# A change to a kernel

A Trainium2 kernel in Tile. Each change is traced through the code before it is run; then its result is given, and at the end why.

## The inputs

From the reference program:

~~~python
D_MODEL = 1024
BATCH = 1
SEQ = 2048
DEPTH = 2
N_MIXERS = 2
CONV_K = 4
EPS = 1e-6
M_INNER = 2 * D_MODEL
M_HEADS = 4
M_DV = M_INNER // M_HEADS
M_DK = M_DV // 2
M_CHUNK = 64
R_WIDTH = 3 * D_MODEL // 2
R_BLOCKS = 8
R_BS = R_WIDTH // R_BLOCKS
LRU_C = 8.0
N_A = (DEPTH + 1) // 2
N_B = DEPTH // 2
kernel_name = "hybrid_mlstm_rglru_trunk"
_drawn_inputs = setup_inputs
def setup_inputs(seed: int = 0) -> dict:
    key = jax.random.key(seed)
    ks = iter(jax.random.split(key, 32))
    nrm = lambda shape, scale: jax.random.normal(next(ks), shape, jnp.float32) * scale
    i_w = 3 * M_INNER + 2 * M_HEADS
    lam_u = jax.random.uniform(next(ks), (N_B, R_WIDTH), jnp.float32, 0.9, 0.999)
    sig = lam_u ** (1.0 / LRU_C)
    b_f = jnp.broadcast_to(jnp.linspace(3.0, 6.0, M_HEADS, dtype=jnp.float32), (N_A, M_HEADS))
    return {
        "x": nrm((BATCH, SEQ, D_MODEL), 1.0),
        "ln_g": 1.0 + nrm((DEPTH, D_MODEL), 0.05),
        "final_g": 1.0 + nrm((D_MODEL,), 0.05),
        "m_w_in": nrm((N_A, D_MODEL, i_w), D_MODEL ** -0.5),
        "m_conv_w": nrm((N_A, CONV_K, M_INNER), CONV_K ** -0.5),
        "m_conv_b": nrm((N_A, M_INNER), 0.02),
        "m_w_q": nrm((N_A, M_HEADS, M_DV, M_DK), M_DV ** -0.5),
        "m_w_k": nrm((N_A, M_HEADS, M_DV, M_DK), M_DV ** -0.5),
        "m_w_v": nrm((N_A, M_HEADS, M_DV, M_DV), M_DV ** -0.5),
        "m_b_i": nrm((N_A, M_HEADS), 0.1),
        "m_b_f": b_f + nrm((N_A, M_HEADS), 0.1),
        "m_norm_w": 1.0 + nrm((N_A, M_INNER), 0.05),
        "m_skip": 1.0 + nrm((N_A, M_INNER), 0.05),
        "m_w_out": nrm((N_A, M_INNER, D_MODEL), M_INNER ** -0.5),
        "r_w_in": nrm((N_B, D_MODEL, 2 * R_WIDTH), D_MODEL ** -0.5),
        "r_conv_w": nrm((N_B, CONV_K, R_WIDTH), CONV_K ** -0.5),
        "r_conv_b": nrm((N_B, R_WIDTH), 0.02),
        "r_w_a": nrm((N_B, R_BLOCKS, R_BS, R_BS), R_BS ** -0.5),
        "r_b_a": nrm((N_B, R_WIDTH), 0.02),
        "r_w_x": nrm((N_B, R_BLOCKS, R_BS, R_BS), R_BS ** -0.5),
        "r_b_x": nrm((N_B, R_WIDTH), 0.02),
        "r_lam": jnp.log(sig / (1.0 - sig)),
        "r_w_out": nrm((N_B, R_WIDTH, D_MODEL), R_WIDTH ** -0.5),
    }
def setup_inputs(seed=0):
    import zlib
    import numpy as np
    out = dict(_drawn_inputs(seed))
    spreads = {}
    factors = {'m_conv_b': 3.146,
     'm_b_i': 200.0,
     'm_skip': 3.378,
     'r_b_a': 52.608,
     'r_b_x': 23.994,
     'm_norm_w': 3.182}
    for name, (base, spread) in spreads.items():
        noise = np.random.default_rng([zlib.crc32(name.encode()), seed]).standard_normal(out[name].shape)
        drawn = base * np.exp(spread * noise) if base else spread * noise
        out[name] = __import__('jax').numpy.asarray(drawn.astype(out[name].dtype))
    for name, factor in factors.items():
        out[name] = (out[name] * factor).astype(out[name].dtype)
    return out
~~~

## The kernel

This version passes the check below. Parts that the changes do not touch are left out, as marked.

~~~python
from contextlib import ExitStack
import concourse.bass as bass
import concourse.tile as tile
from concourse import mybir
from concourse.masks import make_identity
F32 = mybir.dt.float32
F32R = mybir.dt.float32r
I32 = mybir.dt.int32
AF = mybir.ActivationFunctionType
ALU = mybir.AluOpType
PSUM = bass.MemoryType.PSUM
P = 128
T = 2048
DM = 1024
KD = DM // P
TB = 512
NTB = T // TB
NTC = T // P
H = 4
DV = 512
DK = 256
KV = DV // P
MI = H * DV
EPS = 1e-6
VEC = [("g0", 8), ("g1", 8), ("gf", 8), ("mcw", 64), ("mcb", 16), ("nw", 16), ("sk", 16),
       ("rcw", 48), ("rcb", 12), ("rba", 12), ("rbx", 12), ("lam", 12)]
VOFF = {}
_o = 0
for _n, _w in VEC:
    VOFF[_n] = _o
    _o += _w
NVEC = _o
class Slab:
    def __init__(self, K, ctx, gain, paired=False, banks=None):
        self.K, self.nc, self.gain, self.paired = K, K.nc, gain, paired
        self.other = {}
        self.wide = 512 if paired else 516
        if paired:
            self.ta = ctx.enter_context(K.tc.tile_pool(name="ta" + gain, bufs=1, reuse_waits="tile"))
        tc = K.tc
        self.tp = ctx.enter_context(tc.tile_pool(name="tp" + gain, bufs=1, reuse_waits="tile"))
        self.rg = ctx.enter_context(tc.tile_pool(name="rg" + gain, bufs=8, reuse_waits="tile"))
        self.pm = (banks or ctx).enter_context(tc.tile_pool(name="ps" + gain, bufs=8, space=PSUM, reuse_waits="tile"))
# ... lines 44 to 50 stand in the diff
                self.places[nm, j] = self.place(nm, j)
    def pair(self, nm, j, dtype=F32):
        return (self.ta if nm in ("t3", "u22", "t1") else self.tp).tile([P, 2 * TB], dtype, tag=f"{nm}{j}", name=f"{nm}{j}")
    def wk(self, name):
        return self.rg.tile([P, 516], F32, tag="wk", name=name, bufs=10)
    def wkr(self, name):
        return self.rg.tile([P, 516], F32R, tag="wk", name=name, bufs=10)
    def psum(self, name):
        return self.pm.tile([P, 512], F32, tag="mm", name=name)
    def slot(self, w=512):
        return self.rg.tile([P, 2 * self.wide], F32R, tag="s", name="s")[:, 0:2 * w]
    def raw(self):
        return self.rg.tile([P, self.wide], F32, tag="raw", name="raw", bufs=8)[:, 0:512]
    def rawr(self):
        return self.rg.tile([P, self.wide], F32R, tag="raw", name="raw", bufs=8)[:, 0:512]
    def raws(self, src, names):
        out = {}
        for nm in names:
            out[nm] = self.raw()
            self.nc.sync.dma_start(out[nm], src[:, ("11", "21", "22", "12").index(nm)])
        return out
    def split(self, t, keep=None):
        w = t.shape[1]
        both = self.slot(w)
        hi, lo = both[:, 0:w], both[:, w:2 * w]
        self.K.split_into(hi, lo, t, "a", "v")
        if keep is not None:
            self.nc.gpsimd.dma_start(keep, both.bitcast(F32))
        return hi, lo
    def kept(self, keep, w=512):
        both = self.slot(w)
        self.got = self.nc.sync.dma_start(both.bitcast(F32), keep)
        return both[:, 0:w], both[:, w:2 * w]
    def weights(self, src, keep, again, part=None):
        if part == "early":
            A = self.raws(src, ("11", "12"))
            return {nm: self.split(A[nm]) for nm in A}
        out = {}
        if again:
            A = self.raws(src, ("22",) if part else ("11", "12", "22"))
            for nm in ("11", "s2", "s3", "12", "s1", "22", "s4"):
                if nm[0] == "s":
                    out[nm] = self.kept(keep[int(nm[1]) - 1])
                elif nm in A:
                    out[nm] = self.split(A[nm])
            return out
        A = self.raws(src, ("21", "22", "11", "12") if part else ("11", "21", "22", "12"))
        def comb(a, b, op):
            t = self.rx.tile([P, 516], F32, tag="sum", name="sum", bufs=3)[:, 0:512]
            self.nc.vector.tensor_tensor(t, a, b, op=op)
            return t
        if part is None:
# ... lines 103 to 107 left out
        if part is None:
# ... lines 109 to 113 left out
    def invrms(self, acc):
        rc = self.rg.tile([P, 4], F32, tag="rc", name="rc", bufs=4)
        self.K.stats_sum(self.rg, self.pm, [acc], rc, "mm")
        return rc
    def rows(self, rc):
        pb = self.psum("rows")
        for c in range(4):
            self.nc.tensor.matmul(pb[:, c * P:(c + 1) * P], rc[:, c:c + 1].to_broadcast([P, P]), self.K.ident,
# ... lines 122 to 130 left out
    def take(self, nm, j):
        return self.places.pop((nm, j), None) or self.place(nm, j)
    def operand(self, nm, j, src, eng):
        hi, lo = (t[:, 0:TB] for t in self.take(nm, j))
        self.K.split_into(hi, lo, src, "a", eng)
        return hi, lo
    def scale(self, xs, rc, row=None, ks=range(KD)):
        pb = self.rows(rc) if rc is not None else row
        if row is not None and rc is not None:
            self.nc.scalar.copy(row, pb)
            pb = row
        for k in ks:
            self.nc.vector.scalar_tensor_tensor(xs[k], xs[k], self.K.v(self.gain, k), pb, op0=ALU.mult, op1=ALU.mult)
# ... lines 144 to 146 left out
    def temp(self, nm, x, j):
# ... lines 148 to 152 left out
        self.places.pop((nm, j), None)
# ... lines 154 to 160 left out
        eng.tensor_tensor(f, hi.bitcast(F32), lo.bitcast(F32), op=ALU.add)
    def backs(self, U):
        f1 = [self.temp("t1", "h", j) for j in range(4)]
        f2 = [self.temp("t4", "l", j) for j in range(4)]
        for j in range(4):
            self.back(f1[j], U, "u11", j, self.nc.vector)
            self.back(f2[j], U, "u21", j, self.nc.vector)
        return f1, f2
    def combos(self, U, xs, rc, fs, row=None, held=False):
        f1, f2 = fs
        v = self.nc.vector
        pb = self.rows(rc)
        if row is not None:
            self.nc.scalar.copy(row, pb)
            pb = row
        if held:
            us = [self.temp("t4", "l", j) for j in range(4)] + [self.temp("t1", "h", j) for j in range(4)]
        else:
            us = xs if row is not None else [self.x() for _ in range(KD)]
        for j in range(4):
            for k in (j, j + 4):
                v.scalar_tensor_tensor(us[k], xs[k], self.K.v(self.gain, k), pb, op0=ALU.mult, op1=ALU.mult)
            x12, x22 = us[j], us[j + 4]
            t = self.temp("t4", "h", j)
            v.tensor_tensor(t, x22, x12, op=ALU.subtract)
            U["t3", j] = self.operand("t3", j, t, "v")
            v.tensor_tensor(x12, x12, f1[j], op=ALU.subtract)
            v.tensor_tensor(f1[j], f1[j], t, op=ALU.add)
            U["t2", j] = self.operand("t2", j, f1[j], "v")
        for j in range(4):
            U["u22", j] = self.operand("u22", j, us[j + 4], "v")
            if held:
                us[j + 4] = f2[j]
            v.tensor_tensor(us[j + 4], f2[j], f1[j], op=ALU.subtract)
        for j in range(4):
            U["t1", j] = self.operand("t1", j, us[j], "v")
        for j in range(4):
            U["t4", j] = self.operand("t4", j, us[j + 4], "v")
    def product(self, ps, s, U, nm, first, last, resumed=None):
        hi, lo = s
        for j in range(4):
            js = slice(j * P, (j + 1) * P)
            self.K.mm3(ps, hi[:, js], lo[:, js], U[nm, j][0], U[nm, j][1], first and j == 0, last and j == 3,
                     not first if resumed is None else resumed)
    def early(self, n, weights, U, out, mid=()):
        p1, late = [], None
        for i in range(n + 1):
            if i < n:
                W = weights(i)
                a = self.psum("pa")
# ... lines 211 to 217 stand in the diff
            late = W, a
            if i < len(mid) and mid[i]:
                mid[i]()
        return p1
    def group(self, W, U, out, mid={}, p1=None):
        def add(dst, a, b):
            return self.nc.vector.tensor_tensor(dst, a, b, op=ALU.add)
        def also(nm):
            if nm in mid:
                mid[nm]()
        whole = p1 is None
        if whole:
            a = self.psum("pa")
            self.product(a, W["11"], U, "u11", True, True)
            p1 = self.wk("p1")[:, 0:TB]
            self.nc.scalar.copy(p1, a)
        b = self.psum("pb")
        self.product(b, W["s2"], U, "t2", True, True)
        u2 = self.wk("u2")[:, 0:TB]
        add(u2, b, p1)
        also("t2")
        c = self.psum("pc")
        self.product(c, W["s3"], U, "t3", True, True)
        u3 = p1
        add(u3, c, u2)
        if whole:
            self.product(a, W["12"], U, "u21", False, True)
            out(0, 0, lambda d: self.nc.scalar.copy(d, a))()
        also("u21")
        d = self.psum("pd")
        self.product(d, W["s1"], U, "t1", True, True)
        r = out(1, 1, lambda t: add(t, d, u3))
        also("t1")
        self.product(c, W["22"], U, "t4", False, True)
        out(1, 0, lambda t: add(t, c, u2))()
        r()
        also("t4")
        self.product(d, W["s4"], U, "u22", False, True)
        out(0, 1, lambda t: add(t, d, u2))()
class Trunk:
    def __init__(self, ctx, tc, vecs, gbias):
        self.tc = tc
        self.nc = nc = tc.nc
        cp = ctx.enter_context(tc.tile_pool(name="const", bufs=1))
        self.cp = cp
        self.tail = []
        self.vec = cp.tile([P, NVEC], F32, name="vec")
        nc.sync.dma_start(self.vec, vecs)
        self.gb = cp.tile([64, 2], F32, name="gb")
        nc.sync.dma_start(self.gb, gbias)
# ... lines 268 to 280 left out
    def decay_rates(self, part):
        nc = self.nc
        NT = 12
# ... lines 284 to 301 left out
    def mm3(self, out, sh, sl, mh, ml, first, last, resumed=False):
        mm = self.nc.tensor.matmul
        mm(out, sh, mh, start=first, stop=False, skip_group_check=resumed)
# ... lines 305 to 323 left out
    def phase_a1(self, xT, woq, wxz, wout, D):
        tc, nc = self.tc, self.nc
        with ExitStack() as ctx:
            S = Slab(self, ctx, "g0")
            tp, rg, pm = S.tp, S.rg, S.pm
            wk, psum = S.wk, S.psum
# ... lines 330 to 333 left out
            NE = 6
            first = [2 * m + 1 for m in range(NE)]
            middle = [("q", 0), ("s", 0), ("q", 1), ("s", 2), ("q", 2), ("s", 4), ("q", 3), ("s", 6)]
            middle += [("s", i) for i in (8, 10, 12, 14, 13, 15)]
            order = []
            for s in range(2):
                order += [(k, i, s) for k, i in [("early", i) for i in first[2 * s:]] + [("late", i) for i in first] + middle]
            ready = []
            def prefetch(n):
                while order and len(ready) < n + (order[0][0] == "early"):
                    kind, i, s = order.pop(0)
# ... lines 345 to 348 left out
            def stream(n=2, ahead=True):
                if not ahead:
                    prefetch(n)
                with tc.high_priority():
# ... lines 353 to 360 left out
                        A[nm, kk] = t = rg.tile([P, 516], F32, tag="raw", name="raw", bufs=8)
# ... lines 362 to 384 left out
                    s3.append(comb(rg.tile([P, 516], F32, tag="sum", name="sum", bufs=3), A["11", kk], A["21", kk],
                                   ALU.subtract))
# ... lines 387 to 395 left out
            def wout_blocks(k):
                A = {}
                for nm, kk, c in (("11", k, 0), ("21", k, 512), ("22", k + 8, 512), ("12", k + 8, 0)):
                    A[nm] = S.x()
                    self.order((S.got,), (nc.sync.dma_start(A[nm], wout[kk, :, c:c + 512]),))
# ... lines 401 to 417 left out
            def squares(xs, t1=False):
                acc = S.temp("t1", "l", 0) if t1 else wk("acc")[:, 0:TB]
                for k, x in enumerate(xs):
                    if k == 0:
                        nc.scalar.activation(acc, x, AF.Square)
                    else:
                        sq = S.temp("t1", "l", 1 + k % 3) if t1 else wk("sq")[:, 0:TB]
                        nc.scalar.activation(sq, x, AF.Square)
                        nc.vector.tensor_tensor(acc, acc, sq, op=ALU.add)
# ... lines 427 to 432 left out
            def o_group(W, h, s, U):
                def product(banks, w, nm, first):
                    for c in range(4):
                        cs = slice(c * P, (c + 1) * P)
                        for j in range(4):
# ... lines 438 to 440 left out
                            self.mm3(banks[c][:, 0:258], uh[:, cs], ul[:, cs], hi[:, ns], lo[:, ns],
                                     first and j == 0, j == 3, not first)
# ... lines 443 to 446 left out
                def store(t, half, n, c2):
                    c0 = n * 4 + c2 * 2
                    hh = 2 * h + half
                    nc.sync.dma_start(D["o"][c0:c0 + 2, :, hh * 256:(hh + 1) * 256].rearrange("c p n -> p c n"),
                                      t.rearrange("p (c n) -> p c n", c=2)[:, :, 0:256])
                def result(half, n, ps, base):
                    for c2 in range(2):
                        t = wk("os")
                        for c in (c2 * 2, c2 * 2 + 1):
                            d = pair([t, t], c)
                            j = h * 16 + n * 4 + c
                            w = 256 if half else 258
                            if base is None:
# ... lines 460 to 463 left out
                            if half == 0:
                                nc.vector.tensor_copy(G[:, :, j], src[:, 256:258])
                            nc.scalar.activation(d[:, 0:256], src[:, 0:256], AF.Sigmoid)
                        store(t, half, n, c2)
                a = banks("oa")
                product(a, W["11"], "u11", True)
                p1 = [wk("p1"), wk("p1")]
                for c in range(4):
                    nc.scalar.copy(pair(p1, c), a[c][:, 0:258])
# ... lines 473 to 476 left out
                for c in range(4):
                    nc.vector.tensor_tensor(pair(p1, c), pair(p1, c), b[c][:, 0:258], op=ALU.add)
                u2 = p1
                d = banks("oc")
                product(d, W["s3"], "t3", True)
                u3 = [wk("u3"), wk("u3")]
# ... lines 483 to 491 left out
            def xm_out(m2, s):
                prev = {}
                def out(mi, ni, put):
                    m = m2 * 2 + mi
                    n = s * 2 + ni
                    x = wk("xm")
                    put(x[:, 3:3 + TB])
                    def rest():
# ... lines 500 to 503 left out
                        xc = wk("xc")[:, 0:TB]
                        self.conv(xc, x, "mcw", "mcb", m)
                        nc.scalar.activation(xc, xc, AF.Silu)
                        nc.gpsimd.dma_start(D["xc"][m, :, bs], xc)
                    return rest
                return out
            def z_out(m2, s):
                def out(mi, ni, put):
                    z = wk("z")[:, 0:TB]
# ... lines 513 to 521 left out
            with tc.high_priority():
# ... lines 523 to 526 left out
            pb = S.rows(S.invrms(acc))
            U = {}
# ... lines 529 to 534 left out
            for s in range(2):
                t = []
                def stat():
                    t[:] = [S.invrms(acc1), (xs[0:4], xs[4:8])]
                def norm():
                    S.combos(U, x1, *t, held=True)
                p1 = S.early(NE, lambda j: ew[j] if j < 2 * s else stream(1, s), U, lambda j: out_of(first[j], s),
                             ([] if s else [None, None]) + [stat, norm])
                for j, i in enumerate(first):
                    S.group(stream(), U, out_of(i, s), p1=p1[j])
                gates = iter(())
                for j, (kind, i) in enumerate(middle):
# ... lines 547 to 551 left out
                    if kind == "q":
                        o_group(W, i, s, U)
                        if i == H - 1 and s == 1:
                            gates = self.gates(wk, pm, G, D)
                        continue
                    if s == 0 and j == 1:
                        lt = wk("lam")
# ... lines 559 to 566 left out
                    if s or j < len(middle) - 1:
                        n2 = {}
                        if s == 0 and j == len(middle) - 3:
                            rc = []
                            n2 = {"t2": lambda: rc.append(S.invrms(acc)), "t1": lambda: S.scale(xs, rc[0])}
# ... lines 572 to 574 left out
                    with tc.high_priority():
                        er = [S.raws(wxz[i], ("11", "12")) for i in first[0:2]]
# ... lines 577 to 584 left out
                    U = V
# ... lines 586 to 591 left out
    def gates(self, wk, psq, G, D):
# ... lines 593 to 595 left out
        def part(r, w):
            n = -(-w // P)
            if not free or free[0][1] + n > 4:
                free[:] = [(wk("gate"), 0)]
# ... lines 600 to 655 left out
    def split_into(self, hi, lo, src, hi_eng, lo_eng):
        nc = self.nc
        if hi_eng == "a":
            a = nc.scalar.copy(hi, src)
# ... lines 660 to 663 left out
    def order(self, first, then):
        for t in then:
            for f in first:
                if f.ins.engine == t.ins.engine:
                    self.tc.add_manual_dep(t.ins, f.ins.name, mybir.DependencyInfo(
                        mybir.DependencyClass.NoSync, mybir.DependencyReason.DATA), reason="order")
    def phase_a2(self, wq, wk, wv, rgate, rwout, D):
        tc, nc = self.tc, self.nc
        BL = 256
        NB = T // BL
        with ExitStack() as ctx:
            wp = ctx.enter_context(tc.tile_pool(name="w2", bufs=1, reuse_waits="tile"))
            xp = ctx.enter_context(tc.tile_pool(name="x2", bufs=1, reuse_waits="tile"))
            lp = ctx.enter_context(tc.tile_pool(name="l2", bufs=2, reuse_waits="tile"))
# ... lines 678 to 683 left out
            p1 = ctx.enter_context(tc.tile_pool(name="psS", bufs=1, space=PSUM, reuse_waits="tile"))
# ... lines 685 to 697 left out
            def head_weights(h, names):
                w = W.setdefault(h, {})
                for nm in names:
                    src = {"q": wq[h], "k": wk[h], "v0": wv[h, :, :, 0:256], "v1": wv[h, :, :, 256:512]}[nm]
# ... lines 702 to 715 left out
                    if h == 0 and nm[0] == "v":
                        self.order((self.kT,), a)
                    if nm in "qk":
                        if h == 0:
                            self.order(a, self.tail[-4:])
                        else:
                            self.order(self.valued, a)
            def later_weights():
# ... lines 724 to 727 left out
                for src, keep in parts:
                    n = src.shape[-1]
                    raw, hi = (wp.tile([P, KV * 256], F32, tag="wraw", name="wraw", bufs=2)[:, 0:n] for _ in range(2))
                    self.order(self.loaded, (nc.sync.dma_start(raw, src),))
                    yield
                    a, v = self.split_into(hi.bitcast(F32R), raw.bitcast(F32R), raw, "a", "v")
                    self.order(self.valued, (a, v))
# ... lines 735 to 737 left out
            def project(h, b):
# ... lines 739 to 749 left out
                def loads():
# ... lines 751 to 755 left out
                    xc = lp.tile([P, KV, BL], F32, tag="xc", name="xc")
                    nc.sync.dma_start(xc, D["xc"][hs, :, bs].rearrange("k p t -> p k t"))
# ... lines 758 to 764 left out
                    for nm, x in (("xc", xc), ("xm", xm)):
                        hi = xp.tile([P, KV, BL], F32R, tag=nm + "h", name=nm + "h")
                        lo = xp.tile([P, KV, BL], F32R, tag=nm + "l", name=nm + "l")
                        fi = (h, b, nm) == (0, 0, "xc")
                        a = self.split_into(hi, lo, x, "v" if fi else "a", "v")
                        if fi:
                            self.order(a, self.tail[-4:])
                        S[nm] = (hi, lo)
                    S["xcf"] = xc
                def qk():
# ... lines 775 to 778 left out
                    for c in range(2):
                        a = nc.scalar.activation(wgt[:, c], qb[:, c], AF.Exp, bias=self.gT[:, r0 + c:r0 + c + 1],
                                                 scale=-1.0)
                        if (h, b) == (0, 1):
                            self.order((self.kT,), (a,))
                    S["wgt"] = wgt
                    xh, xl = S["xc"]
                    for nm in ("q", "k"):
# ... lines 787 to 803 left out
                        else:
                            self.kT = nc.scalar.copy(t, ps)
# ... lines 806 to 836 left out
                def value(c):
# ... lines 838 to 845 left out
                    self.valued = (nc.scalar.copy(halves(vh[i]), p2),
# ... lines 847 to 850 left out
            def recur(h, b, c, S):
# ... lines 852 to 856 left out
                pn = p1.tile([P, 2, 512], F32, tag="n", name="n")
# ... lines 858 to 936 left out
            with tc.high_priority():
# ... lines 938 to 992 left out
    def phase_b1(self, xT, wout, rwin, D, outT, banks):
        tc, nc = self.tc, self.nc
        NG = 6
        with ExitStack() as ctx:
            S = Slab(self, ctx, "g1", True, banks)
            tp, rg, wk, psum = S.tp, S.rg, S.wk, S.psum
# ... lines 999 to 1001 left out
            order = [("w", (nm, k), s) for s in range(2) for _, nm in steps for k in range(8)]
            first = [NG + i for i in range(NG - 1)]
            order += [(kind, i, 0) for kind in ("early",) for i in first]
            alternate = []
            for i, g in enumerate(first):
                alternate += [("late", g), ("s", i)]
            alternate += [("s", NG - 1), ("s", 2 * NG - 1)]
            order += [(kind, i, 0) for kind, i in alternate]
            rest = [0, 1, 2, 3, 4, 5, 2 * NG - 1]
            order += [("early", i, 1) for i in first[2:]] + [("late", i, 1) for i in first] + [("s", i, 1) for i in rest]
            ready = []
            def stream(n=2):
                with tc.high_priority():
                    while order and len(ready) < n + (order[0][0] == "early"):
                        kind, i, s = order.pop(0)
# ... lines 1017 to 1029 left out
            def y_load(s, q, eng, js=range(4)):
                a, c = int(q[0]) - 1, int(q[1]) - 1
                bs = slice((s * 2 + c) * TB, (s * 2 + c + 1) * TB)
                for j in js:
                    X[s, q, j] = t = S.pair(homes[s][q], j)
                    k = a * 8 + j * 2
                    d = eng.dma_start(t.rearrange("p (k n) -> p k n", k=2),
                                      D["y"][k:k + 2, :, bs].rearrange("k p n -> p k n"))
                    self.order(self.rooted, (d,))
            ahead = [(s, nm, k) for s in range(2) for nm, _ in steps for k in range(8)]
            ys = []
            def get_y():
                with tc.high_priority():
                    while ahead and len(ys) < 3:
                        s, nm, k = ahead.pop(0)
                        j = k // 2
                        def into(q, a, b, op):
                            chain(nc.vector.tensor_tensor(X[s, q, j], X[s, a, j], X[s, b, j], op=op))
                        def chain(v):
                            self.order(self.led, (v,))
                            self.led = (v,)
                        if k % 2 == 0 and nm == "t2":
                            into("11", "11", "12", ALU.add)
                        elif k % 2 == 0 and nm == "t1":
                            into("12", "22", "11", ALU.subtract)
                        elif k % 2 == 0 and nm == "t4":
                            into("21", "21", "11", ALU.subtract)
                        q = {"u11": "11", "t2": "11", "u21": "21", "t3": "12", "t1": "12", "t4": "21", "u22": "22"}[nm]
                        src = X[s, q, j][:, k % 2 * TB:(k % 2 + 1) * TB]
                        t = S.pair("u22", k % 4, F32R)
                        hi, lo = t[:, 0:TB], t[:, TB:2 * TB]
                        a, v = self.split_into(hi, lo, src, "a", "v")
                        chain(v)
                        if (s, nm) == (0, "u11") and k < 4:
                            self.order(self.normed, (a,))
                            if k == 0:
                                self.order((a,), self.tail)
                        if k > 3 and nm == "u11":
                            j = k - 4
                            into("12", "22", "12", ALU.subtract)
                        ys.append((hi, lo))
                return ys.pop(0)
            saccs = {}
            def put_x1(n, half, m, adds):
                b = n
                x = S.x()
                nc.sync.dma_start(x, xT[half * 4 + m, :, b * TB:(b + 1) * TB])
                for t in adds:
                    nc.vector.tensor_tensor(x, x, t, op=ALU.add)
                nc.gpsimd.dma_start(D["x1"][half * 4 + m, :, b * TB:(b + 1) * TB], x)
                if b not in saccs:
                    saccs[b] = row("sacc")
# ... lines 1082 to 1088 stand in the diff
                for i, (nm, _) in enumerate(steps):
                    bank = {"u11": "a", "u21": "a", "t2": "b", "t3": "c", "t4": "c", "t1": "d", "u22": "d"}[nm]
                    again = bank in banks
                    if not again:
                        banks[bank] = [psum("p" + bank) for _ in range(4)]
                    acc = banks[bank]
                    for k in range(8):
                        if s == 0 and nm == "u11" and k == 1:
                            for j in range(4):
                                y_load(0, "22", nc.gpsimd, (j,))
                                y_load(0, "12", nc.gpsimd, (j,))
                        uh, ul = get_y()
                        wh, wl = stream(3)
                        for m in range(4):
                            ms = slice(m * P, (m + 1) * P)
                            self.mm3(acc[m], wh[:, ms], wl[:, ms], uh, ul, not again and k == 0, k == 7, again)
                        if s == 0 and nm == "u11" and k == 4:
                            y_load(0, "21", nc.gpsimd)
                        if s == 0 and nm == "t4" and k == 2:
                            y_load(1, "11", nc.gpsimd)
                        if s == 0 and nm == "t4" and k == 4:
                            y_load(1, "22", nc.gpsimd)
                        if s == 0 and nm == "u22" and k == 1:
                            y_load(1, "12", nc.gpsimd)
                        if s == 1 and nm == "u11" and k == 1:
                            y_load(1, "21", nc.gpsimd)
                        if s == 1 and nm == "u21" and k == 1:
                            for b in range(2):
                                rcs[b] = S.invrms(saccs[b])
                            xs = load(0)
                            S.scale(xs, rcs[0], row("row"))
                            S.parts(U, xs[0:4], "u11", "v")
                            S.parts(U, xs[4:8], "u21", "v")
                        if s == 1 and nm == "t4" and k == 1:
                            x1.extend(load(1, True))
                    for m in range(4):
                        if nm == "u11":
                            u2.append(wk("u2")[:, 0:TB])
                            nc.scalar.copy(u2[m], acc[m])
                        elif nm == "t2":
                            nc.vector.tensor_tensor(u2[m], u2[m], acc[m], op=ALU.add)
                        elif nm == "u21":
                            put_x1(s * 2, 0, m, [acc[m]])
                        elif nm == "t3":
                            u3.append(wk("u3")[:, 0:TB])
                            nc.vector.tensor_tensor(u3[m], u2[m], acc[m], op=ALU.add)
                        elif nm == "t1":
                            put_x1(s * 2 + 1, 1, m, [acc[m], u3[m]])
                        elif nm == "t4":
                            put_x1(s * 2, 1, m, [acc[m], u2[m]])
                        else:
                            put_x1(s * 2 + 1, 0, m, [acc[m], u2[m]])
            def row(name):
                return S.rx.tile([P, 516], F32, tag="sum", name=name, bufs=3)[:, 0:TB]
            def load(b, away=False):
                xs = S.ahead() if away else [S.x() for _ in range(KD)]
                for m, x in enumerate(xs):
                    nc.sync.dma_start(x, D["x1"][m, :, b * TB:(b + 1) * TB])
                return xs
            def xr_out(m2, s):
                def out(mi, ni, put):
                    m, n = m2 * 2 + mi, s * 2 + ni
                    x = wk("xr")
                    put(x[:, 3:3 + TB])
                    def rest():
                        nc.vector.tensor_copy(x[:, 0:3], hist[:, m])
                        nc.vector.tensor_copy(hist[:, m], x[:, TB:TB + 3])
                        c = wk("xc")[:, 0:TB]
                        self.conv(c, x, "rcw", "rcb", m)
                        nc.gpsimd.dma_start(D["xr"][m, :, n * TB:(n + 1) * TB], c)
                    return rest
                return out
            def g_out(m2, s):
                def out(mi, ni, put):
                    m, n = m2 * 2 + mi, s * 2 + ni
                    g = wk("g")[:, 0:TB]
                    put(g)
                    def rest():
                        if s == 1 and m2 == NG - 1:
                            t = wk("gt")[:, 0:TB]
                            nc.scalar.activation(t, g, AF.Tanh, scale=0.5)
                            nc.vector.tensor_scalar(t, t, 0.5, 0.5, op0=ALU.mult, op1=ALU.add)
                            nc.vector.tensor_tensor(g, g, t, op=ALU.mult)
                        else:
                            nc.scalar.activation(g, g, AF.Silu)
                        nc.gpsimd.dma_start(D["g"][m, :, n * TB:(n + 1) * TB], g)
                    return rest
                return out
            def out_of(i, s):
                return g_out(i - NG, s) if i >= NG else xr_out(i, s)
            U, rcs, x1 = {}, {}, []
            with tc.high_priority():
                y_load(0, "11", nc.sync)
            for s in range(2):
                x1_slab(s)
            for s in range(2):
# ... lines 1185 to 1192 stand in the diff
                if s == 1:
                    for i in first:
                        S.group(stream(), U, out_of(i, 1), p1=p1[i])
                    for i in rest[:-1]:
                        S.group(stream(), U, out_of(i, 1))
                    W = stream()
                    S.rxs.close()
                    self.b2 = self.phase_b2(D, outT, S)
                    next(self.b2)
                    S.group(W, U, out_of(rest[-1], 1), {nm: lambda: next(self.b2) for nm in ("t2", "u21")})
                    continue
                for j, (kind, i) in enumerate(alternate):
                    W = stream()
                    if j == 8:
                        xs = load(2)
                    if j < 11:
                        S.group(W, U, out_of(i, s), {"t1": lambda: S.scale(xs, rcs[2])} if j == 10 else {},
                                p1.get(i) if kind == "late" else None)
                        continue
                    V, ew, x3 = {}, [], []
                    with tc.high_priority():
                        er = [S.raws(rwin[i], ("11", "12")) for i in first[0:2]]
                    def after_t2():
                        S.parts(V, xs[0:4], "u11", "v")
                        x3.extend(load(3, True))
                    def after_u21():
                        for e, r in enumerate(er):
                            ew.append({nm: S.operand("t3", e * 2 + q, r[nm], "v") for q, nm in enumerate(r)})
                        S.parts(V, xs[4:8], "u21", "v")
                    S.group(W, U, out_of(i, s), {"t2": after_t2, "u21": after_u21})
                    U, x1 = V, x3
    def phase_b2(self, D, outT, S):
        tc, nc = self.tc, self.nc
        NT = 12
        with ExitStack() as ctx:
            ep = ctx.enter_context(tc.tile_pool(name="e4", bufs=1, side="right", reuse_waits="tile"))
            pm = S.pm
            steps = []
            lag = 5
            def turn(b, i):
                if b < NTB - 1 or i < NT - 3:
                    return i
                return i + 3 if i < 2 * NT - 6 else i - (NT - 3) if i < 2 * NT - 3 else i
            for t in range(8 * NTB + lag):
                if t < 8 * NTB:
                    steps.append(("g", t // 8, t % 8))
                if t >= lag:
                    steps += [("r", (t - lag) // 8, turn((t - lag) // 8, (t - lag) % 8 * 3 + i)) for i in range(3)]
            order, ready = [], []
            for i in range(2):
                parts = []
                for x in range(2):
                    parts.append(S.slot(384))
                    with tc.high_priority():
                        nc.sync.dma_start(parts[x].bitcast(F32), D["gw"][i, :, x * 768:(x + 1) * 768])
                ready.append(parts)
            def fetch(kind, b, i):
# ... lines 1250 to 1252 left out
                if b == 0 and kind == "g" and i > 3:
                    self.order(self.xload, (a,))
                    if i == 4:
                        self.wload = (a,)
                if b == 0 and kind == "r" and i == 0:
                    self.order(self.wload, (a,))
# ... lines 1259 to 1261 left out
            def weights():
                while order and len(ready) < 3:
                    if order[0][0:2] == ("g", 0) and len(ready) == 2:
                        break
                    with tc.high_priority(offset=80 if order[0][0:2] == ("r", 0) else None):
                        ready.append(fetch(*order.pop(0)))
# ... lines 1268 to 1272 left out
            hc = ep.tile([P, NT], F32, name="hcarry")
            nc.vector.memset(hc, 0.0)
            blocks, ahead = {}, []
            def ring(tag, own, bufs):
                pool, n = (ep, 1) if own else (tp if tag == "xc" else rp, bufs)
                return pool.tile([P, 3, TB], F32, tag=tag, name=tag, bufs=n)
            def load(b, p):
                c = ring("xc", p == 0, 3)
# ... lines 1281 to 1289 left out
                if b == 0 and p == 3:
                    self.order(self.xload, (a,))
                    self.xlast = (a,)
                if b == 1 and p == 0:
                    self.order(self.xlast, (a,))
# ... lines 1295 to 1301 left out
                if b == 0 and p == 2:
                    self.order(cast, self.ysplit)
                    self.cast += cast[:1]
                return c, [hi[:, t] for t in range(3)], [lo[:, t] for t in range(3)]
            def second():
                raw = S.slot(512).bitcast(F32), S.slot(256).bitcast(F32)
                hi, lo = [], []
                with tc.high_priority():
# ... lines 1310 to 1317 left out
            def gates(b, p, xs, ys):
# ... lines 1319 to 1323 left out
                    nc.sync.dma_start(t, D["g"][p * 3:p * 3 + 3, :, b * TB:(b + 1) * TB].rearrange("k p t -> p k t"))
                    return t
                xc, xh, xl = xs
                def banks(what):
                    wh, wl = weights()
                    i = 0
                    for nm, tis in what:
                        ps = psum("gate")
                        for ti in tis:
                            ws = slice(i * P, (i + 1) * P)
                            self.mm3(ps, wh[:, ws], wl[:, ws], xh[ti], xl[ti], ti == tis[0], ti == tis[-1])
                            i += 1
                        yield nm, ps
                def rec(to, ps, rows):
                    return nc.scalar.activation(R[rows, to], ps[rows], AF.Tanh, scale=0.5, bias=col(2, p * 3 + to)[rows])
                def inp(to, ps, rows, src):
                    return nc.scalar.activation(G[rows, to], ps[src], AF.Tanh, scale=0.5, bias=col(3, p * 3 + to)[rows])
                def rates(to):
                    t = p * 3 + to
                    nc.scalar.activation(A[:, to], R[:, to], AF.Exp, scale=col(0, t), bias=col(0, t))
                    nc.scalar.activation(R[:, to], R[:, to], AF.Tanh, scale=col(1, t), bias=col(1, t))
                every, low, high = slice(0, P), slice(0, 64), slice(64, P)
                for nm, ps in banks((("r0", (0, 1)), ("low", (0, 1)), ("high", (1, 2)))):
                    if nm == "r0":
                        rec(0, ps, every)
                        rates(0)
                    elif nm == "low":
                        rec(1, ps, low)
                        a = inp(1, ps, low, high)
                        if b == 0 and p == 1:
                            self.order(self.cast[1:], (a,))
                    else:
                        rec(1, ps, high)
                        inp(1, ps, high, low)
                        rates(1)
                yield
                for nm, ps in banks((("r2", (1, 2)), ("i0", (0, 1)), ("i2", (1, 2)))):
                    if nm == "r2":
                        after = (rec(2, ps, every),)
                        if b == 0 and p == 1:
                            self.order(self.cast, after)
                        rates(2)
                        nc.scalar.activation(R, R, AF.Sqrt, scale=-0.25)
                        g = None if early else gate()
                        nc.vector.scalar_tensor_tensor(R, A, 1.0, R, op0=ALU.add, op1=ALU.mult)
                    else:
                        self.order(after, (inp(int(nm[1]), ps, every, every),))
                nc.vector.scalar_tensor_tensor(xc, G, 1.0, xc, op0=ALU.add, op1=ALU.mult)
                nc.vector.tensor_tensor(R, R, xc, op=ALU.mult)
                for to in range(3):
# ... lines 1374 to 1380 stand in the diff
                    g = gate()
                nc.vector.tensor_tensor(g, xc, g, op=ALU.mult)
                hi = yp.tile([P, 3, TB], F32R, tag="yh", name="yh")
                lo = yp.tile([P, 3, TB], F32R, tag="yl", name="yl")
# ... lines 1385 to 1390 stand in the diff
            def block(b):
                ys = blocks[b] = []
                if b == 0:
                    with tc.high_priority():
                        xs = load(b, 0)
                    yield
                else:
                    xs = load(b, 0)
                for p in range(4):
                    nxt = load(b, p + 1) if p < 3 and (b or p) else None
                    yield from gates(b, p, xs, ys)
                    xs = nxt or (ahead and ahead.pop())
            def x2_out(b):
                bs = slice(b * TB, (b + 1) * TB)
                ys = blocks[b]
                x2, sacc = [], None
                last = b == NTB - 1
                accs = {}
                held = []
                for j in range(2 * NT):
                    half, k = divmod(turn(b, j), NT)
                    if k == 0:
                        accs[half] = [psum("acc") for _ in range(4)]
                    acc = accs[half]
                    held.append((k, weights()))
                    if not last or half == 0 or k < NT - 3 or k == NT - 1:
                        for m in range(4):
                            ms = slice(m * P, (m + 1) * P)
                            for i, (wh, wl) in held:
                                self.mm3(acc[m], wh[:, ms], wl[:, ms], ys[i][0], ys[i][1], i == 0, i == NT - 1)
                        held = []
                    if k < NT - 1:
                        yield
                        continue
                    for m in range(4):
                        x = xp.tile([P, TB], F32, tag="x2", name="x2", bufs=8)
                        a = nc.sync.dma_start(x, D["x1"][half * 4 + m, :, bs])
                        if b == 0:
                            self.order(self.rload, (a,))
                        nc.vector.tensor_tensor(x, x, acc[m], op=ALU.add)
                        x2.append(x)
                        if sacc is None:
                            sacc = tp.tile([P, TB], F32, tag="sacc", name="sacc")
                            nc.scalar.activation(sacc, x, AF.Square)
                        else:
                            sq = tp.tile([P, TB], F32, tag="sq", name="sq", bufs=3)
                            nc.scalar.activation(sq, x, AF.Square)
                            if last and half == 1 and m == 3:
                                sums = [sacc, sq]
                            else:
                                nc.vector.tensor_tensor(sacc, sacc, sq, op=ALU.add)
# ... lines 1442 to 1451 left out
                if not last:
                    pb, rb = rb, tp.tile([P, TB], F32, tag="rb", name="rb")
                    nc.scalar.copy(rb, pb)
# ... lines 1455 to 1468 left out
            tp = ctx.enter_context(tc.tile_pool(name="t4", bufs=2, reuse_waits="tile"))
            wp = ctx.enter_context(tc.tile_pool(name="w4", bufs=4, reuse_waits="tile"))
            yp = ctx.enter_context(tc.tile_pool(name="y4", bufs=4, reuse_waits="tile"))
            order += steps[2:]
# ... lines 1473 to 1537 left out
def trunk_kernel(tc, xT, woq, wxz, wq, wk, wv, wout, rwin, rgate, rwout, vecs, gbias, outT):
    with ExitStack() as ctx:
        K = Trunk(ctx, tc, vecs, gbias)
        D = {}
        for n, shape in (("o", [NTC, P, MI]), ("xm", [16, P, T]), ("xc", [16, P, T]), ("sz", [16, P, T]),
# ... lines 1543 to 1546 left out
        K.phase_a1(xT, woq, wxz, wout, D)
        K.phase_a2(wq, wk, wv, rgate, rwout, D)
        K.phase_b(xT, wout, rwin, D, outT)
_INS = ["xT", "woq", "wxz", "wq", "wk", "wv", "wout", "rwin", "rgate", "rwout", "vecs", "gbias"]
# ... lines 1551 to 1569 left out
~~~

## The check

Each version is built for the chip and then run in the instruction-level simulator with its race detector on. The run must end, and the outputs must be finite and agree with the reference within bounds. A version can fail by a data race, a semaphore race, a deadlock, NaN or inf, wrong values, a read of memory that it has not written, or a refusal by the build. The simulator fills memory that was never written with NaN and refuses most reads of bytes that still belong to an earlier tile. Tile gives a tile its slot at its first write; tiles of one tag take their slots in the order in which the code first writes them, while other ready work may be reordered; a deadlock over slots is found when the kernel is built. The race detector takes semaphore waits and drains, with what follows from them, as order. Queue order serves between TensorE's matmuls and transposes, except in the row-tile case below; on another engine it does not order a compute instruction's write after an earlier compute instruction's read, whatever the distance. It also counts as data races, when nothing orders them, two engines on one PSUM bank and 32-partition quadrant, reads included; two matmuls from different row tiles of one tiling mode into one bank and quadrant; and two Pool instructions in which different Q7 cores both read or both write the same 16 partitions, the cores being counted from each operand's start partition. A wait on an engine's compute instruction covers its earlier compute instructions. Most reads of SBUF or PSUM bytes last written under another tensor's name are refused, padding included.

## Change 1, to the kernel above

~~~diff
--- before.py
+++ after.py
@@ -44,7 +44,7 @@
         self.rx, self.rxs = self.rg, ExitStack()
         if paired:
             self.rx = self.rxs.enter_context(tc.tile_pool(name="rx" + gain, bufs=8, side="right", reuse_waits="tile"))
-        self.places = {}
+        self.places, self.square = {}, None
     def fix(self):
         for nm in ("u11", "t2", "t3", "u21", "t1", "t4", "u22"):
             for j in range(4):
@@ -211,7 +211,10 @@
                 self.product(a, W["11"], U, "u11", True, True)
                 p1.append(self.wk("p1")[:, 0:TB])
                 with self.K.tc.high_priority():
-                    self.nc.scalar.copy(p1[i], a)
+                    first = self.nc.scalar.copy(p1[i], a)
+                if self.square is not None:
+                    self.K.order((first,), (self.square,))
+                    self.square = None
             if late:
                 self.product(late[1], late[0]["12"], U, "u21", False, True)
                 out(i - 1)(0, 0, lambda d: self.nc.scalar.copy(d, late[1]))()
@@ -1082,7 +1085,7 @@
                     nc.scalar.activation(saccs[b], x, AF.Square)
                 else:
                     sq = wk("sq")[:, 0:TB]
-                    nc.scalar.activation(sq, x, AF.Square)
+                    S.square = nc.scalar.activation(sq, x, AF.Square)
                     nc.vector.tensor_tensor(saccs[b], saccs[b], sq, op=ALU.add)
             def x1_slab(s):
                 banks, u2, u3 = {}, [], []
@@ -1185,8 +1188,9 @@
                 def norm():
                     S.combos(U, x1, rcs[s * 2 + 1], S.backs(U))
                 def stat():
-                    for b in (2, 3):
-                        rcs[b] = S.invrms(saccs[b])
+                    with tc.high_priority():
+                        for b in (2, 3):
+                            rcs[b] = S.invrms(saccs[b])
                 p1 = S.early(len(first), lambda j: ew[j] if j < 2 * s else stream(1), U, lambda j: out_of(first[j], s),
                              (norm,) if s else (norm, stat))
                 p1 = dict(zip(first, p1))
@@ -1374,7 +1378,7 @@
                     t = p * 3 + to
                     nc.vector.tensor_tensor_scan(xc[:, to], A[:, to], R[:, to], hc[:, t:t + 1], op0=ALU.mult,
                                                  op1=ALU.add)
-                nc.scalar.copy(hc[:, p * 3:p * 3 + 3], xc[:, :, TB - 1])
+                carry = nc.scalar.copy(hc[:, p * 3:p * 3 + 3], xc[:, :, TB - 1])
                 if early:
                     yield
                     ahead.append(load(0, 1))
@@ -1385,6 +1389,7 @@
                 a = self.split_into(hi, lo, g, "a", "v")
                 if early:
                     self.cast, self.ysplit = a[:1], a
+                    self.order(a[:1], (carry,))
                 ys += [(hi[:, to], lo[:, to]) for to in range(3)]
                 if not early:
                     yield
~~~

### Trace

1. The diff, hunk by hunk.
- Hunk 1, `Slab.__init__`: adds the Python attribute `self.square = None`. No buffer.
- Hunk 2, `Slab.early`: keeps the handle `first` of the ScalarE copy from PSUM bank `a` (tag `mm`) into `p1[i]` (tag `wk`, bufs 10), and when `self.square` is set calls `order((first,), (self.square,))`, then clears it.
- Hunk 3, `put_x1`: stores the handle of the Square into `sq` (tag `wk`) in `S.square`.
- Hunk 4, `stat` in `phase_b1`: wraps two `invrms` calls (tag `rc`, bufs 4; PSUM tag `mm`) in `high_priority`.
- Hunk 5, `gates` of `phase_b2`: keeps the handle `carry` of the ScalarE copy into `hc`.
- Hunk 6: when `early`, calls `order(a[:1], (carry,))`, `a` coming from `split_into(hi, lo, g, "a", "v")`.

2. Direction of `order`. The signature is `order(self, first, then)`, and the body calls `add_manual_dep(t.ins, f.ins.name, ...)` when the engines match. So each `t` of `then` is made to follow each `f` of `first`. The use `self.order(self.led, (v,))` with `self.led = (v,)` afterwards confirms it: the older instruction is `first`. Both new calls reverse this: an instruction written earlier (`square`, `carry`) follows one written later. Each needs a search for a path from the earlier one to the later one.

3. Hunks 1 and 2 in `phase_a1`. That slab is `Slab(self, ctx, "g0")`; nothing there assigns `S.square`, so the branch never fires.

4. Which Square is held. `x1_slab` runs for s = 0 and 1 before any `early`. `put_x1` is called with n = 2s for `u21` and `t4`, n = 2s+1 for `t1` and `u22`. The list `steps` is left out. Bank `d` serves `t1` then `u22`, and `y_load(1, "12")` sits at `s == 0 and nm == "u22"`, followed by s = 1 `u11`; that fits `u22` last. The held handle is then `put_x1(3, 0, 3, ...)`, call it Q: it reads `x`, writes `sq`, and `tensor_tensor(saccs[3], saccs[3], sq)` reads it. The first `early` (s = 0, i = 0) orders Q after copy C0 of `p1[0]` and clears the handle; i = 1..5 and s = 1 add no edge.

5. Question: does C0 depend on Q by data? C0 reads `a`, written by `product(a, W["11"], U, "u11", True, True)`. `U["u11"]` comes from `S.parts(U, xs[0:4], "u11", "v")` at `s == 1 and nm == "u21" and k == 1`, from `load(0)` and `rcs[0]`, which rest on `saccs[0]`, complete in s = 0. Readers of `saccs[3]` appear only in `stat`, which is `mid[1]`, written after the copies for i = 0 and 1. No data path leads from Q to C0.

6. Question: does C0 depend on Q through the `wk` ring? Both write tag `wk`, and tiles of one tag are first written in code order. Allocations in s = 1, assuming order u11, u21, t2, t3, t1, t4, u22: `u2` four tiles, `sq` three (first call of b = 2 goes to `saccs`), `u3` four, `sq` three, `sq` four, `sq` four with Q's last. Any `wk` use inside `invrms` or between Q and `early` is in lines left out. The next printed `wk` tile is `p1[0]`. Q is the first and only write of its `sq`; C0 is the first write of `p1[0]`. The rule of the tag puts Q's write before C0's. The new edge puts C0 before Q. Both are ScalarE instructions, and the Trainium skill ("PSUM — Partial Sum Buffer") states that ScalarE's queue is strict FIFO, so one issue order must satisfy both. Q before C0 and C0 before Q form a cycle of length two.

7. Is slot shortage also involved? At Q the live `wk` tiles are `u2[3]` at most (its reader, the add into `x`, precedes Q), `u3` released after `t1`, and up to four `sq`. That is well under 10, so capacity would admit `p1[0]` first; only the order rule of step 6 forbids it. The tags agree: `wk("sq")` and `self.wk("p1")` both reach `self.rg.tile([P, 516], F32, tag="wk", name=name, bufs=10)` of the same slab `S`. The explicit `tag="wk"` overrides the differing names. `high_priority` on C0 does not alter the order in which the code writes them. The cycle stands on every schedule.

8. Could the handle be cleared before `early`? The only clearing line is inside `early` after the `order` call. If `steps` ended otherwise, the held Square is still one of the `else` branch, writing a `wk` tile before `p1[0]` in code. The engine test passes, both being `nc.scalar`. The finding does not depend on the unseen list.

9. PSUM ring for `a`. Tag `mm`, 8 slots: banks `c` and `d` hold four each at the end of s = 1; `a` takes a slot released by `c` after the `t4` adds on VectorE, which do not need Q. No second cycle.

10. Hunk 4. Priority changes only ordering; `invrms(saccs[3])` still waits on the last add by data. Tag `rc`: rcs 0 to 3 make four tiles in four slots, as before. Nothing new is read.

11. Hunks 5 and 6. `carry` reads `xc[:, :, TB - 1]` and writes `hc[:, 0:3]` for b = 0, p = 0 (the definition of `early` is left out). `a[0]` is the ScalarE copy of `g` into `hi` (tag `yh`). It needs `tensor_tensor(g, xc, g)`, which reads `xc` after the scans; `carry` only reads `xc`. `hc` was first written by `memset(hc, 0.0)`, so no first write is reordered. Between the two stand `load(0, 1)` and `gate()`; `xc` for p = 0 is in its own pool `ep`, and `load(0, 1)` uses `tp`. The next readers of `hc[:, 0:3]` are the scans of b = 1, far later and tracked. The printed lines show no cycle here.

12. Weighing. No operand, shape or size changes, so space, legality, NaN and value faults have no source, and semaphores remain generated. One fault is found: the edge of hunk 2 demands that `p1[0]` be first written before Q's `sq` in the same tag, against the order of first writes. The forecast is a deadlock found at build. A pass would need the ring to tolerate the inversion, which the stated rule excludes.

Verdict before the run: it deadlocks (chance of passing: 30 in 100).

### Result

The version deadlocked.

~~~text
DeadlockException: Deadlock detected!
Tile sum_21727 (needed by I-21728, InstTensorTensor from kernel.py::100) is waiting for a slot of tag 'sum' (without tag= or offset=, a tile's tag is its name) of pool 'rxg1' (bufs=3); all of that tag's slots are held by sacc_20990, sum_21719, sum_21721.
Tile s_21723 (needed by I-21724, InstTensorCopy from kernel.py::662) is waiting for a slot of tag 's' (without tag= or offset=, a tile's tag is its name) of pool 'rgg1' (bufs=8); all of that tag's slots are held by s_21314, s_21336, s_21355, s_21358, s_21586, s_21589, s_21627, s_21630.
Tile raw_21865 (needed by I-21866, InstDMACopy from kernel.py::70) is waiting for a slot of tag 'raw' (without tag= or offset=, a tile's tag is its name) of pool 'rgg1' (bufs=8); all of that tag's slots are held by raw_21711, raw_21713, raw_21715, raw_21717, raw_21746, raw_21748, raw_21750, raw_21752.
Tile t20_23460 (needed by I-23464, InstDMACopy from kernel.py::1149) is waiting for a slot of tag 't20' (without tag= or offset=, a tile's tag is its name) of pool 'tpg1' (bufs=1); all of that tag's slots are held by t20_21457.
Tile t21_23461 (needed by I-23465, InstDMACopy from kernel.py::1149) is waiting for a slot of tag 't21' (without tag= or offset=, a tile's tag is its name) of pool 'tpg1' (bufs=1); all of that tag's slots are held by t21_21468.
Tile t22_23462 (needed by I-23466, InstDMACopy from kernel.py::1149) is waiting for a slot of tag 't22' (without tag= or offset=, a tile's tag is its name) of pool 'tpg1' (bufs=1); all of that tag's slots are held by t22_21479.
Tile t23_23463 (needed by I-23467, InstDMACopy from kernel.py::1149) is waiting for a slot of tag 't23' (without tag= or offset=, a tile's tag is its name) of pool 'tpg1' (bufs=1); all of that tag's slots are held by t23_21490.
[cut]
~~~

## Trying a fix

Step 6 found it. In tag 'sum' (bufs=3), sacc_20990 is likely `saccs[3]`, stuck behind the unissued Square; the 's' and 'raw' lines would follow, and the message is cut before any 'wk' line. The last Square can take a destination that is no new `wk` tile; squaring `x` in place adds no tile.

~~~diff
--- before.py
+++ after.py
@@ -1085,7 +1085,6 @@
                     nc.scalar.activation(saccs[b], x, AF.Square)
                 else:
-                    sq = wk("sq")[:, 0:TB]
-                    S.square = nc.scalar.activation(sq, x, AF.Square)
-                    nc.vector.tensor_tensor(saccs[b], saccs[b], sq, op=ALU.add)
+                    S.square = nc.scalar.activation(x, x, AF.Square)
+                    nc.vector.tensor_tensor(saccs[b], saccs[b], x, op=ALU.add)
             def x1_slab(s):
                 banks, u2, u3 = {}, [], []
~~~

The held Square no longer makes a first write in `wk`, so `p1[0]` can be written before it and the reversed edge stands alone. The Square must now wait for the store of `x` to `D["x1"]`, which Tile tracks, and `x` lives until the add. No space is added. The left-out code of `S.x` and the `carry` edge remain as risks, with no cycle seen through either. Chance of passing: 80 in 100.

The patched version passed the check.

The run bears out that a Square's `wk` tile closed the cycle. It took that tile from all 28 Squares of the `else` branch at once, but only the held one carries the edge. The patched version was not run on a chip. The patch cures the fault and keeps both edges and the priority change. By the slot rule, moving the held Square alone should do, but that was not run; each of the 28 now waits for its store of `x`, which is more order than the fault asks for. The safety of holding `x` until the add rested on the left-out `S.x`. Neither the `carry` edge nor the priority change was tested alone.

## Why change 1 failed

The deciding rule is the check's stated slot rule: tiles of one tag are first written in the order in which the code writes them. Before the change the last Square and the copy already shared the tag, but no edge ran against that order, so the Square could simply be issued first. The patched Square writes a tile that its load has already written, so it makes no first write.

On a chip. The build stops while the instructions are being ordered, so no program exists and nothing reaches a chip.

The trace in hindsight. Step 6 decided it, with the direction that step 2 fixed. Step 5 is false in "Readers of `saccs[3]` appear only in `stat`": the adds in `put_x1` read it too. They do not feed the copy, so the finding stands. Steps 4 and 6 guessed the left-out `steps` order, and the run does not settle it, because the patch moves the Squares of every call. Steps 9 and 11 rested partly on left-out lines. The patched version keeps the priority change and the `carry` edge, and its pass bears out steps 10 and 11 in that combination. The doubt in step 12 about a tolerated inversion falls with the deadlock.

To carry over. When a change adds a manual ordering edge that makes an instruction written earlier follow one written later, check whether the later one already has to come after the earlier, directly or through a chain. Two first writes of tiles of one tag are such a case without any data between them: an edge against their order deadlocks the build, even with slots free.
